# A change to a kernel

A Trainium2 kernel in Tile. Each change is traced through the code before it is run; then its result is given, and at the end why.

## The inputs

From the reference program:

~~~python
D_MODEL = 2048
BATCH = 1
SEQ = 256
DEPTH = 2
GRID_W = 64
CTX_LEN = 256
HEAD_DIM = 128
N_Q_HEADS = 8
N_KV_HEADS = 2
Q_PER_KV = N_Q_HEADS // N_KV_HEADS
ATTN_W = N_Q_HEADS * HEAD_DIM
KV_W = N_KV_HEADS * HEAD_DIM
Q_BLOCK = 128
ATTN_SCALE = HEAD_DIM ** -0.5
ROPE_THETA = 10000.0
AXIS_DIM = HEAD_DIM // 2
N_FREQ = AXIS_DIM // 2
CONV_CH = 1024
CONV_WIDTH = 31
CHUNK = 128
SGU_W = D_MODEL
SGU_GROUPS = 8
SGU_GW = SGU_W // SGU_GROUPS
EV_SPLITS = [KV_W, 2 * KV_W, 2 * KV_W + ATTN_W, 2 * KV_W + 2 * ATTN_W,
             2 * KV_W + 2 * ATTN_W + 2 * CONV_CH]
EV_IN = 2 * KV_W + 2 * ATTN_W + 3 * CONV_CH
EV_MIX = ATTN_W + CONV_CH
OD_IN = 3 * SGU_W
N_EVEN = (DEPTH + 1) // 2
N_ODD = DEPTH // 2
EPS = 1e-6
_first_inputs = first_inputs
_narrow_inputs = first_inputs
DEPTH_2 = 1
ATTN_HEADS = 8
ATTN_HEAD_DIM = 128
ATTN_WIDTH = ATTN_HEADS * ATTN_HEAD_DIM
SSM_WIDTH = D_MODEL // 4
SSM_GROUP = 16
SSM_GROUPS = SSM_WIDTH // SSM_GROUP
SSM_STATE = 64
DT_MIN = 1e-3
def setup_inputs(seed=0):
    out = dict(first_inputs(seed))
    for name, value in second_inputs(seed + 1).items():
        if name != "x":
            out[name + "_2"] = value
    return out
def setup_inputs(seed=0):
    import zlib
    import numpy as np
    out = dict(_drawn_inputs(seed))
    spreads = {}
    factors = {'b_ada_2': 8.0,
     'norm1_w_2': 8.0,
     'b_forget_2': 8.0,
     'q_norm_w_2': 8.0,
     'k_norm_w_2': 8.0,
     'ssm_A_re_2': 64.0,
     'ssm_A_im_2': 64.0,
     'ssm_log_dt_2': 64.0,
     'ssm_B_re_2': 64.0,
     'ssm_B_im_2': 64.0,
     'ssm_C_re_2': 64.0,
     'ssm_C_im_2': 64.0,
     'ssm_D_2': 8.0,
     'w_glu_2': 8.0,
     'b_glu_2': 8.0,
     'w_ssm_up_2': 3.148,
     'norm2_w_2': 8.0,
     'w_peer_q_2': 4.836,
     'peer_sub_keys_2': 4.858,
     'peer_u_2': 5.439,
     'peer_v_2': 4.847}
    for name, (base, spread) in spreads.items():
        noise = np.random.default_rng([zlib.crc32(name.encode()), seed]).standard_normal(out[name].shape)
        drawn = base * np.exp(spread * noise) if base else spread * noise
        out[name] = __import__('jax').numpy.asarray(drawn.astype(out[name].dtype))
    for name, factor in factors.items():
        out[name] = (out[name] * factor).astype(out[name].dtype)
    return out
~~~

## The kernel

This version passes the check below. Parts that the changes do not touch are left out, as marked.

~~~python
import math
from collections import deque
from contextlib import ExitStack
import numpy as np
import concourse.bass as bass
import concourse.tile as tile
from concourse import mybir
F32 = mybir.dt.float32
F32R = mybir.dt.float32r
I32 = mybir.dt.int32
U32 = mybir.dt.uint32
AF = mybir.ActivationFunctionType
ALU = mybir.AluOpType
AX = mybir.AxisListType
PSUM = bass.MemoryType.PSUM
DRAM = bass.MemoryType.DRAM
D = 2048
# ... lines 18 to 37 left out
def _pack(parts):
    at, out = 0, []
# ... lines 40 to 44 left out
    return np.ascontiguousarray(np.concatenate(out, axis=1))
def _shape_consts():
# ... lines 47 to 61 left out
    at, out = 0, []
# ... lines 63 to 67 left out
    rope = np.stack([cos, sin], 0).reshape(2, 2, 128, 128).transpose(2, 0, 1, 3)
# ... lines 69 to 71 left out
def layout(inp):
# ... lines 73 to 111 left out
    k, q, za, glu, zb = w[:, :512], w[:, 512:1536], w[:, 1536:2560], w[:, 2560:4608], w[:, 4608:]
# ... lines 113 to 125 left out
    a["pq"] = _blocks(f["w_peer_q_2"][0])
    a["pu"] = _blocks(f["peer_u_2"][0].T)
# ... lines 128 to 133 stand in the diff
        for g in gs:
            for kc in kcs:
                p.append(("w", name, g, kc))
    def ada(kind, l, v):
        return [(kind, l, v, k) for k in range(NK)]
# ... lines 139 to 150 stand in the diff
    p = _mix(p, n, side, 48)
    n = len(p)
    w("odo", range(4), range(4))
    p = _mix(p, n, ada("adaD", 2, 2), 16)
# ... lines 155 to 169 left out
def _mix(p, start, side, span):
    head, tail = p[:start], p[start:]
    out, done = [], 0
    for i, it in enumerate(tail):
        out.append(it)
        want = min(len(side), -(-(i + 1) * len(side) // span))
        out += side[done:want]
# ... lines 177 to 182 stand in the diff
        self.hi, self.lo = hi, lo
    def h(self, kt):
        return self.hi[kt // 4][:, kt % 4, :]
    def l(self, kt):
# ... lines 187 to 193 stand in the diff
        except StopIteration:
            self.done = True
            return None
class K:
    def __init__(self, tc, ins, out, dbg=None, stages=("1", "2", "3", "4")):
        self.tc, self.nc, self.ins, self.out, self.dbg, self.stages = tc, tc.nc, ins, out, dbg, stages
        self.threads = []
        self.keep = {}
    def ar(self, name, dtype=F32, shape=(128, 4, 256)):
        return self.arena.tile(list(shape), dtype, name=name, tag="p4", bufs=NAR)
    def ms(self, name, shape=(128, 512)):
        return self.psm.tile(list(shape), F32, name=name, tag="ms", bufs=4)
    def acc(self, name, shape=(128, 4, 256)):
        return self.psa.tile(list(shape), F32, name=name, tag="acc", bufs=2)
    def sm(self, name, shape, dtype=F32, bufs=2):
        return self.small.tile(list(shape), dtype, name=name, tag=name + "x".join(map(str, shape[1:])), bufs=bufs)
# ... lines 210 to 217 left out
    def issue(self):
        while self.issued < len(self.plan) and self.issued - self.prepped + sum(r[2] is None for r in self.ready) < RAW:
            it = self.plan[self.issued]
            t = self.wr.tile([128, 2048], F32, name="raw", tag="raw", bufs=RAW)
            if it[0] == "w":
                src = self.ins[it[1]][it[2], it[3]]
            else:
                src = self.ins["ada%d" % it[1]][it[3] * 128:(it[3] + 1) * 128, it[2] * 2048:(it[2] + 1) * 2048]
            self.nc.sync.dma_start(t, src)
            self.raws.append(t)
# ... lines 228 to 250 stand in the diff
                self.prep()
# ... lines 252 to 317 stand in the diff
        if k == 0:
            self.keep["adaps", l, v] = self.ms("adaps")
        ps = self.keep["adaps", l, v]
        c = self.silc[l]
        for q in range(4):
            w = self.silcc[:, k, :] if l == 0 and v < 2 else c[:, k, 0:1].to_broadcast([128, 32])
            nc.tensor.matmul(ps[32 * q:32 * q + 32, :], w, raw[:, q * 512:(q + 1) * 512],
                             start=(k == 0), stop=(k == NK - 1))
# ... lines 326 to 341 stand in the diff
        pt = self.ms("adapt", (128, 4, 128))
        for b in range(4):
            nc.tensor.transpose(pt[:, b, :], sb.rearrange("p a b -> p (a b)")[:, b * 128:(b + 1) * 128], self.cst("ident"))
        bias = self.col("ada_b%d" % l)[:, v * 16:(v + 1) * 16].rearrange("p (q b) -> p q b", b=4)
        for j in range(2 if (l == 0 and v < 2) else 1):
            m = self.mods[l, v, j]
            nc.vector.tensor_add(m.rearrange("p (q b) -> p q b", b=4),
                                 pt.rearrange("p b (q j) -> p q b j", q=4)[:, :, :, 16 * j], bias)
            self.mod_done(l, v, j)
        yield 0.2
    def ada_d(self, it, raw):
        nc = self.nc
        _, l, v, k = it
        if k == 0:
            self.keep["adaacc", l, v] = (self.ar("adaacc"), self.ar("adaacc"))
        accs = self.keep["adaacc", l, v]
        c = self.silc[l]
        for j in range(2):
            o = accs[j].rearrange("p a b -> p (a b)")
            if k == 0:
                nc.vector.tensor_scalar(o, raw[:, j * 1024:(j + 1) * 1024], c[:, k, 0:1], None, op0=ALU.mult)
# ... lines 363 to 372 stand in the diff
                             self.ones[:, 0:1], start=(b == 0), stop=True, skip_group_check=True)
        nc.vector.tensor_add(self.mods[l, v, 0], pt, self.col("ada_b%d" % l)[:, v * 16:(v + 1) * 16])
        self.mod_done(l, v, 0)
        yield 0.2
    def mod_done(self, l, v, j):
        scales = {(0, 1): "ng0", (1, 1): "ng1", (2, 1): "n1", (2, 4): "n2"}
        if (l, v) in scales:
            g = self.col(scales[l, v])
            m = self.mods[l, v, j]
            self.nc.vector.scalar_tensor_tensor(m, m, 1.0, g, op0=ALU.add, op1=ALU.mult)
# ... lines 383 to 403 stand in the diff
        if scale is None:
            nc.scalar.activation(sq, xg, AF.Square)
# ... lines 406 to 430 stand in the diff
        self.nc.scalar.activation(h, m, AF.Copy)
        self.nc.vector.tensor_sub(l, m, h.bitcast(F32))
        return h, l
    def begin(self, es):
        tc, nc = self.tc, self.nc
        pool = lambda n, **k: es.enter_context(tc.tile_pool(name=n, bufs=1, **k))
        self.consts = pool("consts")
        self.small = pool("small")
        self.wr, self.wh, self.wl = pool("wr"), pool("wh"), pool("wl")
# ... lines 440 to 442 left out
        self.dram = pool("dram", space=DRAM)
        es.enter_context(tc.manual_schedule())
# ... lines 445 to 451 stand in the diff
        nc.gpsimd.dma_start(self.pk, self.ins["pk"])
        nc.gpsimd.dma_start(self.sc, self.ins["sc"])
        self.ones = self.consts.tile([128, 128], F32, name="ones")
        nc.vector.memset(self.ones, 1.0)
        self.silc = {}
        self.mods, self.modok = {}, set()
        nmod = {0: [(0, 0), (0, 1), (1, 0), (1, 1), (2, 0)], 1: [(v, 0) for v in range(3)], 2: [(v, 0) for v in range(6)]}
        for l in range(3):
            for v, j in nmod[l]:
                self.mods[l, v, j] = self.consts.tile([128, 16], F32, name=f"mod{l}{v}{j}")
# ... lines 462 to 470 left out
    def cut(self, plan):
# ... lines 472 to 475 left out
        a = sum((ad[s] for s in self.stages), [])
        for it in plan:
            if it[0] == "w":
                if it[1] in w:
                    keep.append(it)
# ... lines 481 to 491 stand in the diff
        if self.dbg is not None and name in self.dbg:
            self.nc.gpsimd.dma_start(self.dbg[name], ap)
    def dump_x(self, name):
        if self.dbg is not None and name in self.dbg:
            for g in range(4):
# ... lines 497 to 514 stand in the diff
            assert self.prepped > n
    def headnorm(self, ps, nh, gains, rope, dests, name):
        nc = self.nc
        w = nh * 128
        a = self.ar(name + "a")
        b = self.ar(name + "b")
# ... lines 521 to 536 stand in the diff
                S = gains[1][:, s, None, :].to_broadcast([128, nh, 128])
                bh = bv[:, s, :].rearrange("p (h d) -> p h d", d=128)
                ah = av[:, s, :].rearrange("p (h d) -> p h d", d=128)
# ... lines 540 to 560 left out
    def rope_tables(self):
# ... lines 562 to 567 left out
        tb = self.ar("ropeg")
        tv = tb.rearrange("p a b -> p (a b)").rearrange("p (w c s d) -> p w c s d", w=2, c=2, s=2)
        for w in range(2):
            g = gr[:, w * 128:(w + 1) * 128]
            for c in range(2):
                nc.vector.tensor_mul(tv[:, w, c], rv[:, c], g[:, None, :].to_broadcast([128, 2, 128]))
# ... lines 574 to 596 stand in the diff
            yp = self.ar("ypad", F32, (128, 2, 256 + 2 * PAD))
            nc.vector.memset(yp[:, :, 0:PAD], 0.0)
# ... lines 599 to 604 stand in the diff
        px = self.acc("kv", (128, 2, 512))
        px = [px[:, 0, :], px[:, 1, :]]
        self.gemm_tok("ev", 4, range(4), [hc, h], [pc, px])
        for s in range(2):
            nc.scalar.activation(V[:, s, :], px[s][:, 256:512], AF.Copy)
            nc.scalar.activation(V[:, 2 + s, :], pc[s][:, 256:512], AF.Copy)
        gk = self.ar("gk", F32, (128, 128))
        nc.gpsimd.dma_start(gk, self.ins["rows"][0:1, 128:256].partition_broadcast(128))
# ... lines 613 to 629 stand in the diff
            t = self.ar("szb")
            nc.scalar.activation(t, ps, AF.Silu)
            szb.append(t)
        mix = Split([None] * 4, [None] * 4)
# ... lines 634 to 645 left out
    def wait_plan(self, *keys):
        self.wait_mod(*keys) if any(k not in self.modok for k in keys) else None
    def out_proj(self, name, act, gate, nstat=1, scale=None):
        nc = self.nc
        if nstat == 2:
            both = self.ms("ss", (128, 2, 256))
# ... lines 652 to 666 stand in the diff
                nc.scalar.activation(sq, self.x[g], AF.Square)
# ... lines 668 to 675 stand in the diff
        for c in range(2):
            ch = 2 * g + c
            o = acc[:, (2 * g + c) % 4, :]
            a0 = COLS["dww"][0] + ch * CONV_W
            w = lambda t: self.pk[:, a0 + t:a0 + t + 1]
            nc.vector.tensor_scalar(o, yp[:, c, 0:256], w(0), self.col("dwb", ch), op0=ALU.mult, op1=ALU.add)
            yield 0.3
            for t in range(1, CONV_W):
                nc.vector.scalar_tensor_tensor(o, yp[:, c, t:t + 256], w(t), o, op0=ALU.mult, op1=ALU.add)
# ... lines 685 to 715 stand in the diff
                ch = 4 * i + a
                nc.scalar.activation(t[:, a, :], t[:, a, :], AF.Silu, bias=self.col("elb", ch), scale=self.col("elg", ch))
            yield 1.2
        for i, t in enumerate(acc):
            nc.vector.tensor_mul(t, t, szb[i])
            mix.hi[2 + i], mix.lo[2 + i] = self.split(t, "mix")
            yield 2.3
# ... lines 723 to 729 stand in the diff
            ps = self.ms("S")
            nc.tensor.matmul(ps, q[:, s * 128:(s + 1) * 128], kT[:, kv, :], start=True, stop=True)
            mx = self.sm("mx", (128, 1), bufs=12)
            nc.vector.tensor_reduce(mx, ps, axis=AX.X, op=ALU.max, negate=True)
            nc.vector.tensor_scalar(mx, mx, ATTN_SCALE, None, op0=ALU.mult)
            sm = self.sm("sm", (128, 1), bufs=12)
            nc.scalar.activation(P[:, s, :], ps, AF.Exp, bias=mx, scale=ATTN_SCALE, accum_out=sm)
            nc.vector.reciprocal(sm, sm)
            nc.scalar.activation(P[:, s, :], P[:, s, :], AF.Copy, scale=sm)
        yield 1.6
        yield "n"
        PT = self.ar("PT")
        for k2 in range(2):
            pt = self.ms("PTp", (128, 2, 256))
            for k in range(2):
                for s in range(2):
                    kt = 2 * k2 + k
                    nc.tensor.transpose(pt[:, k, s * 128:(s + 1) * 128], P[:, s, kt * 128:(kt + 1) * 128], self.cst("ident"))
            nc.scalar.activation(PT[:, 2 * k2:2 * k2 + 2, :], pt, AF.Copy)
        yield "n"
        po = self.ms("po", (128, 256))
        for kt in range(4):
            nc.tensor.matmul(po, V[:, kt, kv * 128:(kv + 1) * 128], PT[:, kt, :], start=(kt == 0), stop=(kt == 3))
        nc.scalar.activation(out, po, AF.Copy)
        yield 0.1
    def layer1(self):
# ... lines 756 to 775 left out
        ts = []
# ... lines 777 to 788 left out
    def sgu_ln(self, v, vs):
# ... lines 790 to 795 left out
        for s in range(2):
# ... lines 797 to 800 left out
            sq = self.ar("vsq")
            for j in range(2):
                nc.scalar.activation(sq, v[s][j], AF.Square, bias=mu, accum_out=q[:, j:j + 1])
            yield "n"
# ... lines 805 to 811 stand in the diff
                nc.vector.tensor_mul(v[s][j], v[s][j], lnr[j])
# ... lines 813 to 815 left out
    def sgu_mix(self, g, ln, v, ws, bs, ug, zs, mix):
        nc = self.nc
# ... lines 818 to 824 stand in the diff
        for f2 in range(2):
            sg = 2 * g + f2
            ps = self.ms("mixp", (128, 2, 2, 128))
# ... lines 828 to 838 left out
        mix.hi[g], mix.lo[g] = self.split(m, "mix")
        yield 2.2
    def block2(self):
# ... lines 842 to 854 left out
                nc.vector.scalar_tensor_tensor(self.x[g][:, a, :], self.x[g][:, a, :], self.col("fg", 4 * g + a), r1,
                                               op0=ALU.mult, op1=ALU.mult)
        self.dump_x("x2")
        uT = self.ar("uT")
        ps = self.gemm("w2", 0, range(4), h)
# ... lines 860 to 866 left out
        qT = [self.ar("qT") for _ in range(2)]
        kT = [self.ar("kT") for _ in range(2)]
        V = [self.ar("V") for _ in range(2)]
# ... lines 870 to 883 left out
        at = Split([None] * 2, [None] * 2)
        n0 = sum(t in self.threads for t in hn + [cb])
        heads = [self.add_at(n0 + j, self.attn2(j, qT[j // 4][:, j % 4, :], kT[j // 4][:, j % 4, :], V, at, hn + [cb])) for j in range(8)]
# ... lines 887 to 893 left out
        ps = self.gemm("wglu", 0, [0], gl)
# ... lines 895 to 915 left out
    def forget(self, h):
        nc = self.nc
        wf = self.col("wf")
        wh = self.ar("wfh", F32R, (128, 128))
        wl = self.ar("wfl", F32R, (128, 128))
# ... lines 921 to 923 left out
        ps = self.ms("fp", (128, 256))
# ... lines 925 to 935 left out
        nc.scalar.activation(e, e, AF.Exp, scale=-1.0)
# ... lines 937 to 958 left out
        self.cq = self.sm("cq", (128, 2, 8), bufs=1)
        nc.vector.tensor_copy(self.cq, pt)
        yield 0.1
# ... lines 962 to 968 stand in the diff
        ps = self.ms("S", (128, 384))
        eh = self.cst("ident")[0:8, h:h + 1].to_broadcast([8, 128])
        nc.tensor.matmul(ps[:, 0:128], q[:, 0:128], k[:, 0:128], start=True, stop=False, skip_group_check=True)
        nc.tensor.matmul(ps[:, 0:128], eh, self.ncum[:, 0:128], start=False, stop=True, skip_group_check=True)
        nc.tensor.matmul(ps[:, 128:384], q[:, 128:256], k, start=False, stop=False, skip_group_check=True)
# ... lines 974 to 1028 left out
        nc.scalar.activation(c, x, AF.Sin, scale=0.5)
# ... lines 1030 to 1032 left out
    def ssm_params(self):
# ... lines 1034 to 1054 left out
        X = self.ar("ssmx")
# ... lines 1056 to 1100 left out
    def ssm_thread(self, uT, gl):
# ... lines 1102 to 1104 left out
        py = None
        it = self.cst("iota_t")
        for i in range(8):
            xk = self.ar("ssm_x", F32, (128, 2, 512))
            x, k = xk[:, 0, :], xk[:, 1, :]
            for j in range(2):
                ct, a = 2 * (i // 4) + j, i % 4
                st = 4 * ct + a
# ... lines 1113 to 1119 left out
            for j in range(2):
                ct, a = 2 * (i // 4) + j, i % 4
                st = 4 * ct + a
# ... lines 1123 to 1136 left out
            for j in range(2):
                ct, a = 2 * (i // 4) + j, i % 4
                st = 4 * ct + a
# ... lines 1140 to 1154 left out
            for j in range(2):
                ct, a = 2 * (i // 4) + j, i % 4
                st = 4 * ct + a
# ... lines 1158 to 1167 left out
        gl.hi[0], gl.lo[0] = self.split(y, "gl")
        yield 1.1
    def peer(self):
# ... lines 1171 to 1179 left out
        self.wd = self.dram.tile([8, 128, 128, 32], F32, name="wd")
# ... lines 1181 to 1189 left out
        for ph in range(PHASES):
            A = LazySplit(self, npg)
            for g in range(npg):
                ps = self.gemm("pu", npg * ph + g, range(4), h)
                raw = self.ar("raw_a")
                nc.scalar.activation(raw, ps, AF.Gelu)
                A.th[g] = self.add(self.weigh(A, g, npg * ph + g, raw, wt))
            for g in range(4):
                ps = self.gemm("pv", g, range(npg * ph, npg * ph + npg), A)
                for a in range(4):
                    k = 4 * g + a
                    nc.vector.scalar_tensor_tensor(self.x[g][:, a, :], ps[:, a, :], self.mods[2, 5, 0][:, k:k + 1],
                                                   self.x[g][:, a, :], op0=ALU.mult, op1=ALU.add)
                if ph == PHASES - 1:
                    nc.scalar.dma_start(self.out[:, g * 1024:(g + 1) * 1024], self.x[g].rearrange("p a t -> p (a t)"))
# ... lines 1205 to 1211 stand in the diff
        nc.vector.tensor_mul(raw.rearrange("p i (b t) -> p i b t", b=8), raw.rearrange("p i (b t) -> p i b t", b=8),
                             w.rearrange("p b i t -> p i b t"))
        yield 1.1
        A.hi[g], A.lo[g] = self.split(raw, "A")
        yield 1.1
    def topk(self, g, q, sk, sel, prev):
# ... lines 1218 to 1220 left out
        for tt in range(2):
            ps = self.ms("sco", (128, 4, 128))
            for hp in range(4):
                c = (4 * g + hp) % 8
                nc.tensor.matmul(ps[:, hp, :], q[:, hp, tt * 128:(tt + 1) * 128], skf[:, c * 128:(c + 1) * 128],
                                 start=(hp == 0), stop=True, skip_group_check=True)
# ... lines 1227 to 1233 stand in the diff
        nc = self.nc
        W = self.ar("scw", F32, (128, 512))
# ... lines 1236 to 1265 left out
        sm = self.sm("tsum", (128, 2))
# ... lines 1267 to 1269 left out
        nc.vector.tensor_reduce(sm, tv, axis=AX.X, op=ALU.add)
# ... lines 1271 to 1279 left out
        nc.vector.max(val[:, 8:16], w)
        nc.vector.max_index(idx[:, 8:16], val[:, 8:16], w)
# ... lines 1282 to 1288 stand in the diff
            for tt in range(2):
                nc.tensor.transpose(pt[:, tt * 128:(tt + 1) * 128], sel[:, w, tt, :], self.cst("ident"))
# ... lines 1291 to 1296 stand in the diff
                o = self.ar("oneh", F32, (128, 2, 4, 128))
                for j in range(4):
                    t = tb * 32 + t4 * 4 + j
# ... lines 1300 to 1313 stand in the diff
            st = self.stages
            if "3" in st:
                self.params = self.add(self.ssm_params())
            if "1" in st:
# ... lines 1318 to 1326 left out
            if "4" in st:
                if "3" not in st:
                    self.restart(1)
                self.peer()
    def restart(self, n):
        self.x = self.load_x("x", "xT")
# ... lines 1333 to 1339 stand in the diff
        self.hi, self.lo = [None] * n, [None] * n
    def h(self, kt):
        self.k.finish(self.th[kt // 4])
        return super().h(kt)
_OUT = (128, 16 * T)
def build(nc, arrays, dbg=None, stages=("1", "2", "3", "4")):
    ins = {k: nc.dram_tensor(f"in_{k}_dram", v.shape, mybir.dt.from_np(v.dtype), kind="ExternalInput").ap() for k, v in arrays.items()}
# ... lines 1347 to 1358 left out
~~~

## The check

Each version is built for the chip and then run in the instruction-level simulator with its race detector on. The run must end, and the outputs must be finite and agree with the reference within bounds. A version can fail by a data race, a semaphore race, a deadlock, NaN or inf, wrong values, a read of memory that it has not written, or a refusal by the build. The simulator fills memory that was never written with NaN and refuses most reads of bytes that still belong to an earlier tile. Tile gives a tile its slot at its first write; tiles of one tag take their slots in the order in which the code first writes them, while other ready work may be reordered; a deadlock over slots is found when the kernel is built. The race detector takes semaphore waits and drains, with what follows from them, as order. Queue order serves between TensorE's matmuls and transposes, except in the row-tile case below; on another engine it does not order a compute instruction's write after an earlier compute instruction's read, whatever the distance. It also counts as data races, when nothing orders them, two engines on one PSUM bank and 32-partition quadrant, reads included; two matmuls from different row tiles of one tiling mode into one bank and quadrant; and two Pool instructions in which different Q7 cores both read or both write the same 16 partitions, the cores being counted from each operand's start partition. A wait on an engine's compute instruction covers its earlier compute instructions. Most reads of SBUF or PSUM bytes last written under another tensor's name are refused, padding included.

## Change 1, to the kernel above

~~~diff
--- before.py
+++ after.py
@@ -128,6 +128,7 @@
     a["pv"] = _blocks(f["peer_v_2"][0])
     return a
 PHASES = 4
+EV_ORDER = (0, 4, 1, 5, 6, 2, 3, 7, 8, 9, 10)
 def make_plan():
     p = []
     def w(name, gs, kcs):
@@ -139,12 +140,12 @@
     for k in range(NK):
         p.append(("adaP", 0, 1, k))
         p.append(("adaP", 0, 0, k))
-    w("ev", range(0, 4), range(4))
-    w("ev", range(4, 11), range(4))
+    n = len(p)
+    for g in EV_ORDER:
+        w("ev", [g], range(4))
+    w("evo", range(4), range(4))
     side = ada("adaP", 0, 2) + ada("adaP", 1, 1) + ada("adaP", 1, 0)
-    p = _mix(p, len(p) - 28, side, 28)
-    n = len(p)
-    w("evo", range(4), range(4))
+    p = _mix(p, n, side, 54)
     n = len(p)
     w("od", range(12), range(4))
     side = ada("adaD", 1, 2) + ada("adaD", 2, 1) + ada("adaD", 2, 0)
@@ -177,6 +178,8 @@
         done = max(done, want)
     return head + out + side[done:]
 RAW = 3
+LOOK = 4
+ROOM = 1.4
 NAR = 33
 class Split:
     def __init__(self, hi, lo):
@@ -187,7 +190,7 @@
         return self.lo[kt // 4][:, kt % 4, :]
 class Thread:
     def __init__(self, gen):
-        self.gen, self.done = gen, False
+        self.gen, self.done, self.wake, self.mod = gen, False, 0, None
     def step(self):
         try:
             return next(self.gen)
@@ -228,23 +231,35 @@
             self.issued += 1
     def prep(self):
         nc = self.nc
-        while self.prepped < len(self.plan):
-            it = self.plan[self.prepped]
+        while self.half is not None or self.prepped < len(self.plan):
+            if self.half is None:
+                it = self.plan[self.prepped]
+                self.issue()
+                raw = self.raws.popleft()
+                self.prepped += 1
+                if it[0] == "adaD":
+                    self.ada_d(it, raw)
+                    self.spend(2.3)
+                    continue
+                if it[0] == "adaP":
+                    self.ready.append((it, raw, None))
+                    return
+                self.half = (it, raw, 0)
+            it, raw, j = self.half
+            hi = self.wh.tile([128, 2, 512], F32R, name="whi", tag="whi", bufs=LOOK)
+            lo = self.wl.tile([128, 2, 512], F32R, name="wlo", tag="wlo", bufs=LOOK)
+            r = raw[:, j * 1024:(j + 1) * 1024]
+            nc.scalar.activation(hi.rearrange("p a n -> p (a n)"), r, AF.Copy)
+            nc.vector.tensor_sub(lo.rearrange("p a n -> p (a n)"), r, hi.bitcast(F32).rearrange("p a n -> p (a n)"))
+            self.ready.append((it + (j,), hi, lo))
+            self.half = (it, raw, 1) if j == 0 else None
             self.issue()
-            raw = self.raws.popleft()
-            self.prepped += 1
-            if it[0] == "w":
-                hi = self.wh.tile([128, 4, 512], F32R, name="whi", tag="whi", bufs=2)
-                lo = self.wl.tile([128, 4, 512], F32R, name="wlo", tag="wlo", bufs=2)
-                nc.scalar.activation(hi.rearrange("p a n -> p (a n)"), raw, AF.Copy)
-                nc.vector.tensor_sub(lo.rearrange("p a n -> p (a n)"), raw, hi.bitcast(F32).rearrange("p a n -> p (a n)"))
-                self.ready.append((it, hi, lo))
-                return
-            if it[0] == "adaD":
-                self.ada_d(it, raw)
-            else:
-                self.ready.append((it, raw, None))
-                return
+            return
+    def ahead(self):
+        while ((self.half is not None or self.prepped < len(self.plan))
+               and sum(r[2] is not None for r in self.ready) < LOOK
+               and sum(r[2] is None for r in self.ready) < RAW - 1):
+            self.prep()
     def take(self, *want):
         while True:
             while not self.ready:
@@ -252,66 +267,81 @@
             it, hi, lo = self.ready.popleft()
             if it[0] == "adaP":
                 self.ada_p(it, hi)
+                self.issue()
                 continue
             assert it[1:] == want, (it, want)
-            while self.prepped < len(self.plan) and not any(r[2] is not None for r in self.ready) and len(self.ready) < RAW - 1:
-                self.prep()
-            self.issue()
             return hi, lo
     def add(self, gen):
+        return self.add_at(len(self.threads), gen)
+    def add_at(self, i, gen):
         t = Thread(gen)
-        self.threads.append(t)
+        self.threads.insert(i, t)
         return t
-    def fill(self, budget=2.3):
+    def add_first(self, gen):
+        return self.add_at(0, gen)
+    def spend(self, us):
+        self.bank -= us
+    def fill(self):
+        self.ahead()
+        self.tick += 1
+        self.bank = min(max(self.bank, -2 * ROOM) + ROOM, 2 * ROOM)
         for t in list(self.threads):
-            while budget > 0:
+            while self.bank > 0 and t.wake <= self.tick:
                 r = t.step()
                 if t.done:
                     self.threads.remove(t)
                     break
-                if r == "n":
+                if isinstance(r, str):
+                    t.wake = self.tick + (2 if r == "n" else 1)
                     break
-                budget -= r
-            if budget <= 0:
+                self.bank -= r
+            if self.bank <= 0:
                 return
     def finish(self, *ts):
         while any(not t.done for t in ts):
-            for t in list(self.threads):
-                t.step()
-                if t.done:
-                    self.threads.remove(t)
-    def gemm(self, name, g, kcs, act, kt0=0, fill=2.3):
+            if not self.rounds([t for t in ts if not t.done]):
+                assert self.rounds([t for t in self.threads if t not in ts])
+    def rounds(self, ts):
+        moved = False
+        for t in ts:
+            moved = (t.step() != "w") or moved
+            if t.done:
+                self.threads.remove(t)
+        return moved
+    def gemm(self, name, g, kcs, act, kt0=0):
         nc = self.nc
         ps = self.acc("ps")
         n_kc = len(kcs)
         for i, kc in enumerate(kcs):
-            hi, lo = self.take(name, g, kc)
-            for a in range(4):
-                kt = kt0 + 4 * i + a
-                first, last = (i == 0 and a == 0), (i == n_kc - 1 and a == 3)
-                for n in range(4):
-                    s = slice(n * 128, n * 128 + 128)
-                    o = ps[:, n, :]
-                    nc.tensor.matmul(o, hi[:, a, s], act.h(kt), start=first and n % 2 == 0, stop=False, skip_group_check=True)
-                    nc.tensor.matmul(o, hi[:, a, s], act.l(kt), start=False, stop=False, skip_group_check=True)
-                    nc.tensor.matmul(o, lo[:, a, s], act.h(kt), start=False, stop=last, skip_group_check=True)
-            self.fill(fill)
+            for j in range(2):
+                hi, lo = self.take(name, g, kc, j)
+                for a in range(2):
+                    kt = kt0 + 4 * i + 2 * j + a
+                    first, last = (kt == kt0), (kt == kt0 + 4 * n_kc - 1)
+                    for n in range(4):
+                        s = slice(n * 128, n * 128 + 128)
+                        o = ps[:, n, :]
+                        nc.tensor.matmul(o, hi[:, a, s], act.h(kt), start=first and n % 2 == 0, stop=False, skip_group_check=True)
+                        nc.tensor.matmul(o, hi[:, a, s], act.l(kt), start=False, stop=False, skip_group_check=True)
+                        nc.tensor.matmul(o, lo[:, a, s], act.h(kt), start=False, stop=last, skip_group_check=True)
+                self.fill()
         return ps
-    def gemm_tok(self, name, g, kcs, acts, outs, fill=2.3):
+    def gemm_tok(self, name, g, kcs, acts, outs):
         nc = self.nc
         n_kc = len(kcs)
         for i, kc in enumerate(kcs):
-            hi, lo = self.take(name, g, kc)
-            for act, out in zip(acts, outs):
-                for a in range(4):
-                    kt = 4 * i + a
-                    first, last = (i == 0 and a == 0), (i == n_kc - 1 and a == 3)
-                    for tt in range(2):
-                        s = slice(tt * 128, tt * 128 + 128)
-                        nc.tensor.matmul(out[tt], act.h(kt)[:, s], hi[:, a, :], start=first, stop=False)
-                        nc.tensor.matmul(out[tt], act.h(kt)[:, s], lo[:, a, :], start=False, stop=False)
-                        nc.tensor.matmul(out[tt], act.l(kt)[:, s], hi[:, a, :], start=False, stop=last)
-            self.fill(fill)
+            for j in range(2):
+                hi, lo = self.take(name, g, kc, j)
+                for act, out in zip(acts, outs):
+                    for a in range(2):
+                        kt = 4 * i + 2 * j + a
+                        first, last = (kt == 0), (kt == 4 * n_kc - 1)
+                        for tt in range(2):
+                            s = slice(tt * 128, tt * 128 + 128)
+                            nc.tensor.matmul(out[tt], act.h(kt)[:, s], hi[:, a, :], start=first, stop=False)
+                            nc.tensor.matmul(out[tt], act.h(kt)[:, s], lo[:, a, :], start=False, stop=False)
+                            nc.tensor.matmul(out[tt], act.l(kt)[:, s], hi[:, a, :], start=False, stop=last)
+                self.fill()
     def ada_p(self, it, raw):
         nc = self.nc
         _, l, v, k = it
@@ -326,16 +356,8 @@
         if k == NK - 1:
             sb = self.ar("adasb")
             nc.scalar.activation(sb[:, 0:2, :].rearrange("p a b -> p (a b)"), ps, AF.Copy)
-            self.add_first(self.ada_p_end(l, v, sb))
+            self.add_first(self.ada_p_end(l, v, sb)).mod = (l, v, 0)
             del self.keep["adaps", l, v]
-    def add_at(self, i, gen):
-        t = Thread(gen)
-        self.threads.insert(i, t)
-        return t
-    def add_first(self, gen):
-        t = Thread(gen)
-        self.threads.insert(0, t)
-        return t
     def ada_p_end(self, l, v, sb):
         nc = self.nc
         yield "n"
@@ -363,10 +385,11 @@
             else:
                 nc.vector.scalar_tensor_tensor(o, raw[:, j * 1024:(j + 1) * 1024], c[:, k, 0:1], o, op0=ALU.mult, op1=ALU.add)
         if k == NK - 1:
-            self.add_first(self.ada_d_end(l, v, accs))
+            self.add_first(self.ada_d_end(l, v, accs)).mod = (l, v, 0)
             del self.keep["adaacc", l, v]
     def ada_d_end(self, l, v, accs):
         nc = self.nc
+        yield "n"
         pt = self.ms("adapt", (128, 16))
         for b in range(NK):
             nc.tensor.matmul(pt[:, b:b + 1], accs[b // 8].rearrange("p a b -> p (a b)")[:, (b % 8) * 128:(b % 8) * 128 + 128],
@@ -383,21 +406,27 @@
             if l == 2 and v == 1:
                 self.nc.vector.tensor_mul(m, m, self.col("fg"))
         self.modok.add((l, v, j))
-    def rsqrt(self, out, ss, n, shape, pre=None):
-        nc = self.nc
-        if shape[1] == 256:
+    def rsqrt(self, out, ss, n, shape):
+        for _ in self.rsqrt_steps(out, ss, n, shape):
+            pass
+    def rsqrt_steps(self, out, ss, n, shape):
+        nc = self.nc
+        big = shape[1] == 256
+        if big:
             b = self.ar("rq")
             v, y, t = (b[:, i, :] for i in range(3))
         else:
-            b = self.sm("rq", (128, 3) + tuple(shape[1:]))
+            b = self.sm("rq", (128, 3) + tuple(shape[1:]), bufs=3)
             v, y, t = (b[:, i] for i in range(3))
         nc.vector.tensor_scalar(v, ss, 1.0 / n, EPS, op0=ALU.mult, op1=ALU.add)
         nc.scalar.activation(t, v, AF.Sqrt)
+        yield "n"
         nc.vector.reciprocal(y, t)
         nc.vector.tensor_mul(t, y, y)
         nc.vector.tensor_mul(t, t, v)
         nc.vector.tensor_scalar(t, t, -0.5, 1.5, op0=ALU.mult, op1=ALU.add)
         nc.vector.tensor_mul(out, y, t)
+        yield 1.8 if big else 0.9
     def sumsq(self, xg, g, ps, scale=None, n=4):
         nc = self.nc
         sq = self.ar("sq")
@@ -406,25 +435,33 @@
         else:
             for a in range(4):
                 nc.scalar.activation(sq[:, a, :], xg[:, a, :], AF.Square, scale=self.col(scale, g * 4 + a))
-        r = self.sm("sqr", (128, 256))
+        r = self.sm("sqr", (128, 256), bufs=3)
         nc.vector.tensor_reduce(r, sq.rearrange("p a t -> p t a"), axis=AX.X, op=ALU.add)
         nc.tensor.matmul(ps, self.ones, r, start=(g == 0), stop=(g == n - 1), skip_group_check=True)
     def make_h(self, xg, r, scale, shift, name):
-        nc = self.nc
-        hi, lo = [], []
+        act = Split([None] * 4, [None] * 4)
         for g in range(4):
-            u = self.ar("hu")
-            h = self.ar(name + "h", F32R)
-            l = self.ar(name + "l", F32R)
-            for a in range(4):
-                k = g * 4 + a
-                nc.vector.scalar_tensor_tensor(u[:, a, :], xg[g][:, a, :], scale[:, k:k + 1], r, op0=ALU.mult, op1=ALU.mult)
-                nc.scalar.activation(h[:, a, :], u[:, a, :], AF.Identity, bias=shift[:, k:k + 1])
-                nc.vector.scalar_tensor_tensor(l[:, a, :], u[:, a, :], shift[:, k:k + 1], h[:, a, :].bitcast(F32),
-                                               op0=ALU.add, op1=ALU.subtract)
-            hi.append(h)
-            lo.append(l)
-        return Split(hi, lo)
+            for _ in self.h_group(act, g, xg, r, scale, shift, name):
+                pass
+        return act
+    def h_group(self, act, g, xg, r, scale, shift, name):
+        nc = self.nc
+        u = self.ar("hu")
+        h = act.hi[g] = self.ar(name + "h", F32R)
+        l = act.lo[g] = self.ar(name + "l", F32R)
+        for a in range(4):
+            k = g * 4 + a
+            nc.vector.scalar_tensor_tensor(u[:, a, :], xg[g][:, a, :], scale[:, k:k + 1], r, op0=ALU.mult, op1=ALU.mult)
+            nc.scalar.activation(h[:, a, :], u[:, a, :], AF.Identity, bias=shift[:, k:k + 1])
+            yield 0.4
+        for a in range(4):
+            k = g * 4 + a
+            nc.vector.scalar_tensor_tensor(l[:, a, :], u[:, a, :], shift[:, k:k + 1], h[:, a, :].bitcast(F32),
+                                           op0=ALU.add, op1=ALU.subtract)
+            yield 0.4
+    def h_thread(self, act, xg, r, scale, shift, name):
+        for g in range(4):
+            yield from self.h_group(act, g, xg, r, scale, shift, name)
     def split(self, m, name):
         h = self.ar(name + "h", F32R)
         l = self.ar(name + "l", F32R)
@@ -445,7 +482,8 @@
         self.plan = make_plan()
         self.plan = self.cut(self.plan)
         self.raws, self.ready = deque(), deque()
-        self.issued = self.prepped = 0
+        self.issued = self.prepped = self.tick = 0
+        self.half, self.bank = None, 0.0
         npk = self.ins["pk"].shape[1]
         self.pk = self.consts.tile([128, npk], F32, name="pk")
         self.sc = self.consts.tile([128, SC_ARR.shape[1]], F32, name="sc")
@@ -481,11 +519,30 @@
             elif (it[1], it[2]) in a:
                 keep.append(it)
         return keep
-    def load_x(self, name, key):
+    def ctx_thread(self, hc):
+        nc = self.nc
+        ctx = self.load_x("ctx", "cT", nc.gpsimd)
+        yield "n"
+        yield "n"
+        ps = self.ms("ss", (128, 256))
+        for g in range(4):
+            sq = self.ar("sq")
+            nc.scalar.activation(sq, ctx[g], AF.Square)
+            yield "n"
+            q = self.sm("sqr", (128, 256), bufs=3)
+            nc.vector.tensor_reduce(q, sq.rearrange("p a t -> p t a"), axis=AX.X, op=ALU.add)
+            yield 1.1
+            yield "n"
+            nc.tensor.matmul(ps, self.ones, q, start=(g == 0), stop=(g == 3), skip_group_check=True)
+        yield "n"
+        r = self.sm("r", (128, 256), bufs=2)
+        yield from self.rsqrt_steps(r, ps, D, (128, 256))
+        yield from self.h_thread(hc, ctx, r, self.mods[0, 1, 1], self.mods[0, 0, 1], "c")
+    def load_x(self, name, key, eng=None):
         xg = []
         for g in range(4):
             t = self.ar(name)
-            self.nc.scalar.dma_start(t.rearrange("p a t -> p (a t)"), self.ins[key][:, g * 1024:(g + 1) * 1024])
+            (eng or self.nc.scalar).dma_start(t.rearrange("p a t -> p (a t)"), self.ins[key][:, g * 1024:(g + 1) * 1024])
             xg.append(t)
         return xg
     def dump(self, name, ap):
@@ -497,18 +554,16 @@
                 self.nc.gpsimd.dma_start(self.dbg[name][:, g * 1024:(g + 1) * 1024], self.x[g].rearrange("p a t -> p (a t)"))
     def wait_mod(self, *keys):
         while any(k not in self.modok for k in keys):
-            if self.threads:
-                for t in list(self.threads):
-                    t.step()
-                    if t.done:
-                        self.threads.remove(t)
-                continue
             if self.ready and self.ready[0][0][0] == "adaP":
                 it, raw, _ = self.ready.popleft()
                 self.ada_p(it, raw)
                 self.issue()
                 continue
-            assert not self.ready
+            ends = [t for t in self.threads if t.mod in keys]
+            if ends:
+                self.rounds(ends)
+                continue
+            assert not self.ready and self.half is None
             n = self.prepped
             self.prep()
             self.issue()
@@ -521,16 +576,20 @@
         av = a.rearrange("p a b -> p (a b)")[:, :2 * w].rearrange("p (s w) -> p s w", s=2)
         bv = b.rearrange("p a b -> p (a b)")[:, :2 * w].rearrange("p (s w) -> p s w", s=2)
         for s in range(2):
+            nc.scalar.activation(bv[:, s, :], ps[s], AF.Copy)
             nc.scalar.activation(av[:, s, :], ps[s], AF.Square)
+        return self.headnorm_rest(av, bv, nh, gains, rope, dests)
+    def headnorm_rest(self, av, bv, nh, gains, rope, dests):
+        nc = self.nc
+        yield "n"
         ss = self.sm("hn_s", (128, 2 * nh))
         nc.vector.tensor_reduce(ss, av.rearrange("p s (h d) -> p (s h) d", d=128), axis=AX.X, op=ALU.add)
         r = self.sm("hn_r", (128, 2 * nh), bufs=3)
-        self.rsqrt(r, ss, 128, (128, 2 * nh))
-        for s in range(2):
-            nc.vector.tensor_mul(bv[:, s, :].rearrange("p (h d) -> p h d", d=128),
-                                 ps[s].rearrange("p (h d) -> p h d", d=128),
-                                 r[:, s * nh:(s + 1) * nh, None].to_broadcast([128, nh, 128]))
-        yield 2.6 * nh / 4 + 0.6
+        yield 1.1 * nh / 4
+        yield from self.rsqrt_steps(r, ss, 128, (128, 2 * nh))
+        nc.vector.tensor_mul(bv.rearrange("p s (h d) -> p (s h) d", d=128), bv.rearrange("p s (h d) -> p (s h) d", d=128),
+                             r[:, :, None].to_broadcast([128, 2 * nh, 128]))
+        yield 1.1 * nh / 4
         if rope:
             for s in range(2):
                 C = gains[0][:, s, None, :].to_broadcast([128, nh, 128])
@@ -574,23 +633,21 @@
         return tv
     def layer0(self):
         nc = self.nc
-        self.x = self.load_x("x", "xT")
-        ctx = self.load_x("ctx", "cT")
-        stats = []
-        for xg in (self.x, ctx):
-            ps = self.ms("ss", (128, 256))
-            for g in range(4):
-                self.sumsq(xg[g], g, ps)
-            r = self.sm("r", (128, 256), bufs=2)
-            self.rsqrt(r, ps, D, (128, 256))
-            stats.append(r)
+        self.x = self.load_x("x", "xT", nc.sync)
+        ps = self.ms("ss", (128, 256))
+        for g in range(4):
+            self.sumsq(self.x[g], g, ps)
+        r = self.sm("r", (128, 256), bufs=2)
+        self.rsqrt(r, ps, D, (128, 256))
+        self.wait_mod((0, 0, 0), (0, 1, 0), (0, 0, 1), (0, 1, 1))
+        self.ahead()
+        h = self.make_h(self.x, r, self.mods[0, 1, 0], self.mods[0, 0, 0], "h")
         tv = self.rope_tables()
-        self.wait_mod((0, 0, 0), (0, 1, 0), (0, 0, 1), (0, 1, 1))
-        h = self.make_h(self.x, stats[0], self.mods[0, 1, 0], self.mods[0, 0, 0], "h")
-        hc = self.make_h(ctx, stats[1], self.mods[0, 1, 1], self.mods[0, 0, 1], "c")
+        hc = Split([None] * 4, [None] * 4)
+        thc = self.add(self.ctx_thread(hc))
         cacc = [self.ar("cacc") for _ in range(2)]
         conv = []
-        for g in range(4):
+        def glu(g):
             ps = self.gemm("ev", g, range(4), h)
             sg = self.ar("sg", F32, (128, 2, 256))
             nc.scalar.activation(sg, ps[:, 2:4, :], AF.Sigmoid)
@@ -599,6 +656,8 @@
             nc.vector.memset(yp[:, :, PAD + 256:], 0.0)
             nc.vector.tensor_mul(yp[:, :, PAD:PAD + 256], ps[:, 0:2, :], sg)
             conv.append(self.add(self.conv_taps(g, yp, cacc[g // 2])))
+        glu(0)
+        self.finish(thc)
         kT = self.ar("kT", F32, (128, 2, 512))
         V = self.ar("V")
         pc = [self.ms("kvc") for _ in range(2)]
@@ -613,17 +672,19 @@
         tkc = self.add_first(self.headnorm([p[:, :256] for p in pc], 2, gk, False, [kT[:, j, 256:512] for j in range(2)], "nk"))
         tkx = self.add_first(self.headnorm([p[:, :256] for p in px], 2, (tv[:, 1, 0], tv[:, 1, 1]), True,
                                            [kT[:, j, 0:256] for j in range(2)], "nk"))
+        glu(1)
         qT = [self.ar("qT") for _ in range(2)]
         at = [self.ar("attn") for _ in range(2)]
-        tq, heads = [], []
+        heads = []
         for g in range(2):
             p = self.acc("q", (128, 2, 512))
             p = [p[:, 0, :], p[:, 1, :]]
             self.gemm_tok("ev", 5 + g, range(4), [h], [p])
             t = self.add_first(self.headnorm(p, 4, (tv[:, 0, 0], tv[:, 0, 1]), True, [qT[g][:, j, :] for j in range(4)], "nq"))
             for j in range(4):
-                self.threads.insert(1 + j, Thread(self.attn0(4 * g + j, qT[g][:, j, :], kT, V, at[g][:, j, :], [t, tkc, tkx])))
-                heads.append(self.threads[1 + j])
+                heads.append(self.add_at(1 + 4 * g + j, self.attn0(4 * g + j, qT[g][:, j, :], kT, V, at[g][:, j, :], [t, tkc, tkx])))
+        glu(2)
+        glu(3)
         szb = []
         for g in range(2):
             ps = self.gemm("ev", 7 + g, range(4), h)
@@ -652,15 +713,23 @@
             self.ss = [both[:, 0, :], both[:, 1, :]]
         else:
             self.ss = [self.ms("ss", (128, 256))]
+        st = []
         for g in range(4):
             ps = self.gemm(name, g, range(4), act)
             for a in range(4):
                 k = 4 * g + a
                 nc.vector.scalar_tensor_tensor(self.x[g][:, a, :], ps[:, a, :], gate[:, k:k + 1], self.x[g][:, a, :],
                                                op0=ALU.mult, op1=ALU.add)
-            self.stat_group(g, nstat, scale)
+            self.spend(1.6)
+            if g < 3:
+                st.append(self.add_first(self.stat_group(g, nstat, scale)))
+            else:
+                self.finish(*st)
+                for _ in self.stat_group(g, nstat, scale):
+                    pass
     def stat_group(self, g, nstat, scale):
         nc = self.nc
+        rs = []
         for j in range(nstat):
             sq = self.ar("sq")
             if j == 0:
@@ -668,8 +737,12 @@
             else:
                 for a in range(4):
                     nc.scalar.activation(sq[:, a, :], self.x[g][:, a, :], AF.Square, scale=self.col(scale, g * 4 + a))
-            r = self.sm("sqr", (128, 256))
+            r = self.sm("sqr", (128, 256), bufs=3)
             nc.vector.tensor_reduce(r, sq.rearrange("p a t -> p t a"), axis=AX.X, op=ALU.add)
+            rs.append(r)
+            yield 1.1
+        yield "n"
+        for j, r in enumerate(rs):
             nc.tensor.matmul(self.ss[j], self.ones, r, start=(g == 0 and j == 0), stop=(g == 3), skip_group_check=True)
     def conv_taps(self, g, yp, acc):
         nc = self.nc
@@ -685,31 +758,36 @@
                 yield 0.33
     def sum_ch(self, tiles, square):
         nc = self.nc
-        ps = self.ms("lnsum", (128, 256))
+        rs = []
         for i, t in enumerate(tiles):
             src = t
             if square:
                 src = self.ar("lnsq")
                 nc.scalar.activation(src, t, AF.Square)
-            r = self.sm("sqr", (128, 256))
+            r = self.sm("sqr", (128, 256), bufs=3)
             nc.vector.tensor_reduce(r, src.rearrange("p a t -> p t a"), axis=AX.X, op=ALU.add)
+            rs.append(r)
+            yield 1.1
+        yield "n"
+        ps = self.ms("lnsum", (128, 256))
+        for i, r in enumerate(rs):
             nc.tensor.matmul(ps, self.ones, r, start=(i == 0), stop=(i == len(tiles) - 1), skip_group_check=True)
         return ps
     def conv_ln(self, conv, acc, szb, mix):
         nc = self.nc
         while any(not t.done for t in conv):
-            yield "n"
-        ps = self.sum_ch(acc, False)
+            yield "w"
+        ps = yield from self.sum_ch(acc, False)
         yield "n"
         m = self.sm("lnm", (128, 256), bufs=1)
         nc.vector.tensor_scalar(m, ps, 1.0 / 1024, None, op0=ALU.mult)
         for t in acc:
             nc.vector.tensor_sub(t, t, m[:, None, :].to_broadcast([128, 4, 256]))
         yield 2.3
-        ps = self.sum_ch(acc, True)
+        ps = yield from self.sum_ch(acc, True)
         yield "n"
         r = self.sm("lnm", (128, 256), bufs=1)
-        self.rsqrt(r, ps, 1024, (128, 256))
+        yield from self.rsqrt_steps(r, ps, 1024, (128, 256))
         for i, t in enumerate(acc):
             nc.vector.tensor_mul(t, t, r[:, None, :].to_broadcast([128, 4, 256]))
             for a in range(4):
@@ -723,7 +801,7 @@
     def attn0(self, h, q, kT, V, out, deps):
         nc = self.nc
         while any(not t.done for t in deps):
-            yield "n"
+            yield "w"
         kv = h // 4
         P = self.ar("P", F32, (128, 2, 512))
         for s in range(2):
@@ -805,7 +883,7 @@
             qs = self.sm("vqs", (128, 1))
             nc.vector.tensor_add(qs, q[:, 0:1], q[:, 1:2])
             r = self.sm("vr", (128, 1))
-            self.rsqrt(r, qs, D, (128, 1))
+            yield from self.rsqrt_steps(r, qs, D, (128, 1))
             for j in range(2):
                 nc.vector.tensor_scalar(v[s][j], v[s][j], mu, r, op0=ALU.add, op1=ALU.mult)
                 yield 0.7
@@ -818,7 +896,8 @@
         nc.vector.tensor_mul(ug, ug, zs)
         yield 1.1
         while not ln.done:
-            yield "n"
+            yield "w"
+        yield "n"
         wsf = ws.rearrange("p a b -> p (a b)")
         bsf = bs.rearrange("p a b -> p (a b)")
         m = self.ar("mixed")
@@ -962,7 +1041,7 @@
     def attn2(self, h, q, k, V, at, deps):
         nc = self.nc
         while any(not t.done for t in deps):
-            yield "n"
+            yield "w"
         cm = self.cst("cmask")
         if h % 4 == 0:
             at.hi[h // 4], at.lo[h // 4] = self.ar("ath", F32R), self.ar("atl", F32R)
@@ -1205,7 +1284,7 @@
     def weigh(self, A, g, gg, raw, wt):
         nc = self.nc
         while not wt.done:
-            yield "n"
+            yield "w"
         w = self.ar("wrd", F32, (128, 8, 4, 32))
         nc.sync.dma_start(w, self.wd[:, :, 4 * gg:4 * gg + 4, :].rearrange("b p i t -> p b i t"))
         yield "n"
@@ -1227,7 +1306,7 @@
             nc.scalar.activation(S[:, tt, :], ps.rearrange("p a b -> p (a b)"), AF.Copy)
         yield "n"
         while any(not t.done for t in prev):
-            yield "n"
+            yield "w"
         for tt in range(2):
             yield from self.topk_half(g, tt, S, sel)
     def topk_half(self, g, tt, S, sel):
@@ -1282,7 +1361,7 @@
     def expert_weights(self, tk, sel):
         nc = self.nc
         while any(not t.done for t in tk):
-            yield "n"
+            yield "w"
         cols = self.ar("selT", F32, (128, 3, 256))
         for w in range(3):
             pt = self.ms("selp", (128, 256))
@@ -1291,6 +1370,13 @@
             nc.scalar.activation(cols[:, w, :], pt, AF.Copy)
         yield "n"
         io = self.cst("iota")
+        def products(o, st, t4):
+            pw = self.ms("pw", (128, 4, 128))
+            for j in range(4):
+                nc.tensor.matmul(pw[:, j, :], o[:, 0, j, :], o[:, 1, j, :], start=(j == 0), stop=True, skip_group_check=True)
+            for q in range(4):
+                nc.scalar.activation(st[q][:, :, 4 * t4:4 * t4 + 4], pw[:, :, 32 * q:32 * q + 32].rearrange("p t i -> p i t"), AF.Copy)
+        last = None
         for tb in range(8):
             st = [self.ar("wst", F32, (128, 32, 32)) for _ in range(4)]
             for t4 in range(8):
@@ -1300,14 +1386,19 @@
                     nc.vector.tensor_scalar(o[:, 0, j, :], io, cols[:, 1, t:t + 1], None, op0=ALU.is_equal)
                     nc.vector.tensor_scalar(o[:, 1, j, :], io, cols[:, 0, t:t + 1], cols[:, 2, t:t + 1],
                                             op0=ALU.is_equal, op1=ALU.mult)
-                pw = self.ms("pw", (128, 4, 128))
-                for j in range(4):
-                    nc.tensor.matmul(pw[:, j, :], o[:, 0, j, :], o[:, 1, j, :], start=(j == 0), stop=True, skip_group_check=True)
-                for q in range(4):
-                    nc.scalar.activation(st[q][:, :, 4 * t4:4 * t4 + 4], pw[:, :, 32 * q:32 * q + 32].rearrange("p t i -> p i t"), AF.Copy)
+                if last is not None:
+                    products(*last)
+                last = (o, st, t4)
                 yield 1.1
-            for q in range(4):
-                nc.scalar.dma_start(self.wd[tb][:, 32 * q:32 * q + 32, :], st[q])
+                yield "t"
+                if t4 == 0 and tb > 0:
+                    self.store_w(tb - 1, prev)
+            prev = st
+        products(*last)
+        self.store_w(7, prev)
+    def store_w(self, tb, st):
+        for q in range(4):
+            self.nc.sync.dma_start(self.wd[tb][:, 32 * q:32 * q + 32, :], st[q])
     def run(self):
         with ExitStack() as es:
             self.begin(es)
@@ -1333,7 +1424,8 @@
         both = self.ms("ss", (128, 2, 256))
         self.ss = [both[:, j, :] for j in range(2)]
         for g in range(4):
-            self.stat_group(g, n, "fg")
+            for _ in self.stat_group(g, n, "fg"):
+                pass
 class LazySplit(Split):
     def __init__(self, k, n):
         self.k, self.th = k, [None] * n
~~~

### Trace

1. Hunks, in order.
- Plan: `EV_ORDER`; `_mix(p, n, side, 54)` spreads 48 adaP over ev and evo.
- `LOOK`, `ROOM`; threads gain `wake` and `mod`.
- `prep`/`ahead`/`take`: weight tiles halve to [128, 2, 512], tags `whi`/`wlo`, bufs 4.
- `fill`: a running `bank` replaces the budget. `finish` steps only the named threads.
- `gemm`/`gemm_tok`: two halves per item, one `fill` each.
- `ada_p`, `ada_d`: end threads carry `mod`; `ada_d_end` yields first.
- `rsqrt_steps`, `h_group`, `ctx_thread`: generators; `sqr` and the small `rq` get bufs 3.
- `wait_mod`: steps only the end threads it needs.
- `headnorm`: ScalarE copies PSUM out at once.
- `layer0`: ctx in a thread, ev reordered.
- `out_proj`/`stat_group`/`sum_ch`: statistics become threads holding `sqr` tiles across yields.
- Waiting loops yield "w"; `expert_weights` delays its products and stores by a step; `restart` drains `stat_group`.

2. Weight slots. `ahead` preps only while fewer than 4 weight entries are ready. `take` pops one, the matmuls that read it are emitted, and only then does `self.fill()` call `ahead`. A fifth `whi` therefore always follows, in code, the last reader of the first. Per partition, 4 × 4 KiB equals the old 2 × 8 KiB. This closes.

3. Gemm flags. `first = (kt == kt0)` holds at j=0, a=0 of the first item, and `last` at kt0+15 for four items. With `n % 2 == 0` the start clears each 2 KiB bank once for its two 1 KiB columns. The accumulation is the same sum, with the hi/lo halves in the same order. Nothing changes there.

4. Plan order against calls. The calls are ev 0, 4, 1, 5, 6, 2, 3, then 7, 8 and the rest, as `EV_ORDER` lists. `glu` indexes `cacc[g // 2]` with g ascending. Side (0,2) has 16 of 48 entries, all placed after 18 of the 60 tail items, long before evo uses that gate. (1,1) and (1,0) end after 54, inside evo. `wait_mod` takes `ready[0]` if adaP, then threads with a matching `mod`, so its assertion is not met there.

5. PSUM `ms`, 4 slots. While ev 4 runs, two `kvc` and one `adaps` are live, leaving one for `adapt`, which lives inside one step. `self.finish(thc)` retires the ctx `ss` before the `kvc` tiles are written. Could `headnorm` hold them across yields? No: both activations are emitted before `return self.headnorm_rest(...)`. This fits.

6. Arena at `finish(thc)`: x 4, ctx 4, h 8, c 8, ropeg 1, ypad 1, hu 1, and `ssm_params`' cc, ssmx, ssma and ssmb 4 = 31 of 33. `cacc` has no slot yet because its conv thread was not stepped. This fits too.

7. `sqr`: tag `sqr256`, 3 slots. The old `stat_group` emitted reduce then matmul at once, so at most one tile was pending. Now each j does `rs.append(r)` and `yield 1.1`, then `yield "n"`, and only then `nc.tensor.matmul(self.ss[j], ...)`. With nstat=1, three threads hold one each: 3, and `finish(*st)` precedes g=3. That case fits. With nstat=2 a thread holds two until its fourth resumption.

8. Which projection has nstat=2? The call lines are left out. `out_proj` has the two-row `ss` branch, and `block2` scales x by `fg` and `r1`, which points to the pair; the projection before it is odo. `evo` would then be nstat=1.

9. Do stat threads of odo overlap? The plan puts one adaD (2,2) after each odo item, so `self.spend(2.3)` fires every second tick, while a tick earns 1.4. Each group has 8 ticks and ends with `self.spend(1.6)`. Take the bank at -1 after group 0: -2.6.
- Tick 1, adaD: -4.9, clamped to -2.8, plus 1.4 = -1.4. Tick 2: 0.0, not > 0. Tick 3, adaD: -0.9. Tick 4: 0.5, st0 emits its first reduce, -0.6.
- Tick 5: -1.4. Tick 6: 0.0. Tick 7: -0.9. Tick 8: 0.5, st0 emits its second reduce, -0.6.
- Group 1 ends with st0 holding 2 `sqr`, its matmuls not emitted. Spend: -2.2; `add_first` puts st1 in front.
- The same pattern repeats: st1 takes slot 3 at tick 4 and asks for a fourth at tick 8.

10. Does another start escape? Begin at the cap, 2.8, with no other threads: after spend 1.2; st0 reduces at ticks 1 and 2, yields "n" at 6, finishes at 8. Bank -0.6 after the next spend. st1 then reduces at ticks 4 and 8 of group 2, leaving 2 held. In group 3 st2 takes the third at tick 4 and the fourth soon after, before st1 resumes, being ahead in the list. With adaD on even ticks instead, each thread gets about one step per group: three tiles held, and `finish(*st)` then has st0 emit its second reduce first. That is again a fourth.

11. Does the fourth reduce get a slot? All three holders are read by matmuls that stand later in code. VectorE is held at the reduce. Unless the fourth comes only in `finish`, the matmuls stand behind later odo gemm matmuls on TensorE, which need `lo` tiles from VectorE's later `tensor_sub`. Outside that exception, nothing frees one. There it is a cycle.

12. Remaining places. `expert_weights`: `last` keeps (o, st, t4), and `store_w(tb - 1, prev)` runs after tb's t4=0 step has emitted the previous block's last products, so st is complete. Eight wst tiles are live briefly. `wd` stores move to the sync queue; `weigh` waits on `wt.done`, and the dependence goes through the tile. `sum_ch` holds 2 `sqr`, one thread at a time, within 3. In `conv_ln`, bufs=1 `lnm` is written again after its last reader. No fault seen.

13. Forecast: the fault is the fourth `sqr` tile in the odo statistics, reached from every bank phase tried, and it would appear at build. The reservation is that the odo call and its thread list are not printed. A deadlock over slots is expected.

Verdict before the run: it deadlocks (chance of passing: 17 in 100).

### Result

The version deadlocked.

~~~text
DeadlockException: Deadlock detected!
Tile sqr_8867 (needed by I-8868, InstTensorReduce from kernel.py::741) is waiting for a slot of tag 'sqr256' of pool 'small' (bufs=3); all of that tag's slots are held by sqr_8410, sqr_8541, sqr_8736.
Tile raw_8900 (needed by I-8901, InstDMACopy from kernel.py::229) is waiting for a slot of tag 'raw' (without tag= or offset=, a tile's tag is its name) of pool 'wr' (bufs=3); all of that tag's slots are held by raw_8770, raw_8826, raw_8832.
If the tiles on a line above must be live at the same time, raise bufs= for their tag or give some of them another tag.
  line 1447, in kernel: build(nc, arrays)
  line 1440, in build: with tile.TileContext(nc) as tc:
~~~

## Trying a fix

Steps 7 and 9 to 11 found this: `kernel.py::741` is `stat_group`'s reduce, wanting `sqr_8867` while `sqr_8410`, `sqr_8541` and `sqr_8736` fill the three slots. The `raw_8900` line shows the weight stream stopped too. Overlapping threads are the cause, so each must await its predecessor.

~~~diff
--- before.py
+++ after.py
@@ -723,11 +723,13 @@
             self.spend(1.6)
             if g < 3:
-                st.append(self.add_first(self.stat_group(g, nstat, scale)))
+                st.append(self.add_first(self.stat_group(g, nstat, scale, st[-1:])))
             else:
                 self.finish(*st)
                 for _ in self.stat_group(g, nstat, scale):
                     pass
-    def stat_group(self, g, nstat, scale):
-        nc = self.nc
+    def stat_group(self, g, nstat, scale, prev=()):
+        nc = self.nc
+        while any(not t.done for t in prev):
+            yield "w"
         rs = []
         for j in range(nstat):
~~~

One statistics thread at a time holds at most two `sqr` tiles, and its matmuls are emitted before the next reduces. This also keeps group 0's `start` matmul ahead of group 1's, which `add_first` did not. `finish` moves the oldest thread first, so it still progresses. No space is added. The remaining risk is a hidden later fault, such as arena or PSUM slots in block 2 or peer, where much of the code is not printed. Chance of passing: 62 in 100.

The patched version passed the check.

The run confirms that waiting for `prev` closes the slot cycle; the patched version was not run on a chip. The patch cures the fault. It gives up the overlap between statistics threads, while their overlap with the gemms stays. The wait also puts group 0's `start` matmul before those of later groups, which `add_first` left to the order in which `fill` and `finish` resume the threads; no run tested that order alone. No other printed place clearly needs mending.

## Why change 1 failed

The message shows that all slots of the tag are held; the deciding rule is that a tile keeps its slot until its last access, here the matmul's read, is done. Under `manual_schedule`, a writer must not wait on a slot whose freeing matmul is emitted behind work that needs that writer. Before the change each reduce was followed at once by its matmul, so two slots sufficed.

On a chip. The build stops while the instructions are being ordered, so no program exists and nothing reaches a chip.

The trace in hindsight. The verdict before the run was right, with the right cause. Steps 7, 9 and 11 decided it. Step 9's bank values recompute as written, and its four ticks between a thread's two reduces fit the two equal gaps of 131 in the names. Its repeated pattern also puts only four ticks, with the end of a group, between the pairs, where the names show a longer gap of 195, so the bank phase in the run was likely another one.

Step 1 is false in "`finish` steps only the named threads": when those cannot move, it runs `self.rounds([t for t in self.threads if t not in ts])`.

Step 4 is off by one in two counts that decide nothing: `_mix` rounds up, so the 16 entries of (0,2) are placed after 17 tail items and all 48 after 53.

Step 8 rested on call lines left out. The result points to an `out_proj` with nstat=2, since with nstat=1 the statistics threads hold at most three tiles; that it is odo stays likely. Step 10 lets a later thread run ahead of an earlier one, but the trace does not ask whether group 0's `start` matmul into `self.ss` still comes first. The patched version orders this too.

To carry over. When a helper that allocated, wrote and consumed a tile in one go becomes a generator, count the tiles that all its pending instances can hold across yields, at the largest parameter value, against `bufs`. Where the count exceeds `bufs`, check that the consumer freeing a slot is not emitted behind work that waits on the blocked write.
